# A change to a kernel

A Trainium2 kernel in Tile. Each change is traced through the code before it is run; then its result is given, and at the end why.

## The inputs

From the reference program:

~~~python
D_MODEL = 1024
BATCH = 1
SEQ = 2048
DEPTH = 1
N_META = 16
BLOCK = 128
PAD = BLOCK - N_META
HEAD_DIM = 64
SB_HEADS = 8
SB_WIDTH = SB_HEADS * HEAD_DIM
SWA_Q_HEADS = 16
SWA_KV_HEADS = 2
SWA_GROUP = SWA_Q_HEADS // SWA_KV_HEADS
SWA_WIDTH = SWA_Q_HEADS * HEAD_DIM
SWA_KV_WIDTH = SWA_KV_HEADS * HEAD_DIM
WINDOW = 128
ROPE_THETA = 10000.0
RMS_EPS = 1e-6
SPLITS = (SB_WIDTH, SB_WIDTH, SB_WIDTH, SWA_WIDTH, SWA_KV_WIDTH, SWA_KV_WIDTH, SB_WIDTH, SWA_WIDTH, D_MODEL, D_MODEL)
IN_COLS = sum(SPLITS)
kernel_name = "hybrid_stickbreak_swa_sink_gated"
_drawn_inputs = setup_inputs
def setup_inputs(seed: int = 0) -> dict:
    key = jax.random.key(seed)
    ks = jax.random.split(key, 10)
    f32 = jnp.float32
    x = jax.random.normal(ks[0], (BATCH, SEQ, D_MODEL), f32)
    meta_tokens = jax.random.normal(ks[1], (N_META, D_MODEL), f32)
    norm_gain = 1.0 + 0.02 * jax.random.normal(ks[2], (DEPTH, D_MODEL), f32)
    w_in = jax.random.normal(ks[3], (DEPTH, D_MODEL, IN_COLS), f32) * D_MODEL ** -0.5
    w_branch_sb = jax.random.normal(ks[4], (DEPTH, SB_WIDTH, D_MODEL), f32) * SB_WIDTH ** -0.5
    w_branch_swa = jax.random.normal(ks[5], (DEPTH, SWA_WIDTH, D_MODEL), f32) * SWA_WIDTH ** -0.5
    w_out = jax.random.normal(ks[6], (DEPTH, D_MODEL, D_MODEL), f32) * D_MODEL ** -0.5
    attn_sinks = jax.random.normal(ks[7], (DEPTH, SWA_Q_HEADS), f32)
    final_norm_gain = 1.0 + 0.02 * jax.random.normal(ks[8], (D_MODEL,), f32)
    return {"x": x, "meta_tokens": meta_tokens, "norm_gain": norm_gain, "w_in": w_in,
            "w_branch_sb": w_branch_sb, "w_branch_swa": w_branch_swa, "w_out": w_out,
            "attn_sinks": attn_sinks, "final_norm_gain": final_norm_gain}
def setup_inputs(seed=0):
    import zlib
    import numpy as np
    out = dict(_drawn_inputs(seed))
    spreads = {}
    factors = {'meta_tokens': 4.942, 'norm_gain': 8.0, 'attn_sinks': 8.0, 'final_norm_gain': 3.0}
    for name, (base, spread) in spreads.items():
        noise = np.random.default_rng([zlib.crc32(name.encode()), seed]).standard_normal(out[name].shape)
        drawn = base * np.exp(spread * noise) if base else spread * noise
        out[name] = __import__('jax').numpy.asarray(drawn.astype(out[name].dtype))
    for name, factor in factors.items():
        out[name] = (out[name] * factor).astype(out[name].dtype)
    return out
~~~

## The kernel

This version passes the check below. Parts that the changes do not touch are left out, as marked.

~~~python
from contextlib import ExitStack
import concourse.bass as bass
import concourse.tile as tile
from concourse import mybir
from concourse._compat import with_exitstack
F32 = mybir.dt.float32
F32R = mybir.dt.float32r
I32 = mybir.dt.int32
AF = mybir.ActivationFunctionType
ALU = mybir.AluOpType
AX = mybir.AxisListType
PSUM = bass.MemoryType.PSUM
# ... lines 13 to 15 left out
KT = D // P
# ... lines 17 to 33 left out
FAST = 16
IDLE = 13
PLAIN = 2
C_SBQ, C_SBK, C_SBV, C_SWQ, C_SWK, C_SWV, C_SBZ, C_SWZ, C_GSB, C_GSW = (
    0, 512, 1024, 1536, 2560, 2688, 2816, 3328, 4352, 5376)
def f32(ap):
    return ap.bitcast(F32)
@with_exitstack
def tile_kernel(ctx, tc, x, xt, meta, metat, gain, w_in, w_sb, w_sw, w_out, sinks, fgain,
                cost, sint, ident_c, sel_c, out):
    nc = tc.nc
    V, A, G, T = nc.vector, nc.scalar, nc.gpsimd, nc.tensor
# ... lines 46 to 48 left out
    cp = ctx.enter_context(tc.tile_pool(name="const", bufs=1, side="left"))
# ... lines 50 to 77 left out
    qd = [[dram(f"qd{p}_{g}", [2, P, GT], F32R) for g in range(4)] for p in range(4)]
    kd = [[dram(f"kd{p}_{g}", [2, P, GT + (NM if g == 3 else 0)], F32R) for g in range(4)] for p in range(4)]
    vd = [[dram(f"vd{p}_{g}", [2, P, 4, P], F32R) for g in range(4)] for p in range(4)]
    zs = [[dram(f"zs{p}_{g}", [P, GT]) for g in range(4)] for p in range(4)]
    zw = [[dram(f"zw{p}_{g}", [P, GT]) for g in range(4)] for p in range(8)]
    gs = [[dram(f"gs{p}_{g}", [P, GT]) for g in range(4)] for p in range(8)]
    gw = [[dram(f"gw{p}_{g}", [P, GT]) for g in range(4)] for p in range(8)]
    od = [[dram(f"od{p}_{g}", [2, P, GT]) for g in range(4)] for p in range(4)]
    ow = [[dram(f"ow{p}_{g}", [P, GT]) for g in range(4)] for p in range(8)]
# ... lines 87 to 103 left out
        V.scalar_tensor_tensor(l, acc, scale, f32(h), op0=ALU.mult, op1=ALU.subtract)
# ... lines 105 to 111 left out
        V.tensor_tensor(t, r, r, op=ALU.mult)
        V.tensor_tensor(t, t, ssq, op=ALU.mult)
        V.tensor_scalar(t, t, -0.5, 1.5, op0=ALU.mult, op1=ALU.add)
        V.tensor_tensor(r, r, t, op=ALU.mult)
    clock = [0.0]
    def weave(main, side, ratio, credit=0.0):
        for c in main:
            clock[0] += c
            credit = min(credit + c * ratio, 6.0)
            while credit > 0:
                n = next(side, None)
# ... lines 123 to 133 left out
    def drain(*gens):
        for _ in chain(*gens):
            pass
    wp = ctx.enter_context(tc.tile_pool(name="w", bufs=1, side="right"))
# ... lines 138 to 140 left out
        raw = wp.tile([P, KT, P], F32, tag="raw", name="raw", bufs=2)[:, :w.shape[2], :]
        DMA(raw, w[c0 // P])
        return raw
    def weights(c0, w=w_in, raw=None, split=split, keep=True):
# ... lines 145 to 147 left out
        wh, wl = (wp.tile([P, KT, P], F32R, tag=t, name=t, bufs=3)[:, :n, :] for t in ("wh", "wl"))
# ... lines 149 to 153 left out
        raw = load(c0, w) if raw is None else raw
# ... lines 155 to 157 left out
        kept[key] = [dram(f"{t}_{w.name}_{c0}", [P, n, P], F32R) for t in "hl"]
# ... lines 159 to 165 left out
    def rings():
        lp = cst.enter_context(tc.tile_pool(name="cl", bufs=1, side="left"))
# ... lines 168 to 178 left out
        V.tensor_tensor(a, a, b, op=ALU.mult)
        h, l = ring(), ring()
        A.copy(h, a)
        V.tensor_tensor(l, a, f32(h), op=ALU.subtract)
# ... lines 183 to 188 left out
        V.tensor_tensor(t, h, l, op=ALU.mult)
        h, l = h.bitcast(F32R), l.bitcast(F32R)
        A.copy(h, t)
        V.tensor_tensor(l, t, f32(h), op=ALU.subtract)
# ... lines 193 to 195 left out
        V.tensor_tensor(l, t, f32(h), op=ALU.subtract)
    def slots(tiles):
        it = iter(tiles)
# ... lines 199 to 201 left out
    def outputs_blocks(blk, away, k, ga, gb, ring, stg, free):
        names = "b11", "b21", "t1", "b22"
# ... lines 204 to 206 left out
        for name, kk, g in (("b11", k, ga), ("b21", k + HK, ga), ("t1", k, gb), ("b22", k + HK, gb)):
# ... lines 208 to 210 left out
        b11, b21, b12, b22 = (stg() for _ in names)
        for t, name in zip((b11, b21, b12, b22), names):
# ... lines 213 to 218 left out
        V.tensor_tensor(t3, b22, b12, op=ALU.subtract)
        V.tensor_tensor(b12, b12, b11, op=ALU.subtract)
        part_split(*blk["t1", k], b12)
        part_split(*blk["b22", k], b22)
        V.tensor_tensor(b22, b22, b12, op=ALU.subtract)
        V.tensor_tensor(b21, b21, b22, op=ALU.subtract)
        for name, t in (("t2", b22), ("t3", t3), ("t4", b21)):
# ... lines 226 to 230 left out
    def quarters(raw):
        return raw[:, :HK], raw[:, HK:]
    def fill(*srcs):
        w = [wp.tile([P, KT, P], F32R, tag=t, name=t, bufs=3) for t in ("wh", "wl")]
        parts = [[t[:, i * HK:(i + 1) * HK] for t in w] for i in range(2)]
# ... lines 236 to 247 left out
        V.tensor_tensor(r, low[0], low[1], op=ALU.add)
        V.tensor_tensor(q, r, one[0], op=ALU.subtract)
        yield
        w = fill(r, q)
        V.tensor_tensor(q, one[1], q, op=ALU.subtract)
        V.tensor_tensor(r, one[0], low[0], op=ALU.subtract)
# ... lines 254 to 257 left out
        V.tensor_tensor(r, low2[0], low2[1], op=ALU.add)
        V.tensor_tensor(q, r, two[0], op=ALU.subtract)
        yield
        w = fill(r, low[1])
        V.tensor_tensor(r, two[1], q, op=ALU.subtract)
        yield w
        w = fill(q, r)
        V.tensor_tensor(q, two[0], low2[0], op=ALU.subtract)
        yield w
        yield fill(q, low2[1])
    def branch_by_pairs(groups, blk, ahead, part, bank, new, gate_of, before, during, early):
        ga, gb = groups
        n, m = iter(range(14)), iter(range(14))
        def product(acc, w, name, start=False, stop=False):
            wh, wl = w
            for k in range(HK):
# ... lines 274 to 276 left out
                T.matmul(acc, lhsT=wl[:, k, :], rhs=h, start=False, stop=stop and k == HK - 1, skip_group_check=True)
# ... lines 278 to 285 left out
        def close(d, z, w):
            gt = gate_of(d, ga)
            product(z, w, "t4", stop=True)
            t = part[d, ga] = new(d, ga)
            V.tensor_tensor(t, z, gt, op=ALU.mult)
# ... lines 291 to 295 left out
        rest = lambda: None
        for c in (0, 4):
# ... lines 298 to 302 left out
            rest()
            if c:
                before(next(n))
                acc = bank()
# ... lines 307 to 313 left out
            if not c:
                acc = bank()
# ... lines 316 to 318 left out
            acc = bank()
# ... lines 320 to 322 left out
            x = bank()
# ... lines 324 to 329 left out
            product(x, w[0], "b22", stop=True)
# ... lines 331 to 335 left out
            x = bank()
# ... lines 337 to 342 left out
            close(a + 1, za, w[1])
# ... lines 344 to 348 left out
            product(x, w[1], "b22", stop=True)
# ... lines 350 to 354 left out
            rest = lambda d=b + 1, z=zb, w=w[1]: close(d, z, w)
        return rest
    def finish(ringl, blk, away, blocks, ahead):
        cp = cst.enter_context(tc.tile_pool(name="wb", bufs=1, side="right"))
        banks = iter(range(1 << 30))
        loaded = [None]
        def bank():
            return ps("gzt"[next(banks) % 3])
# ... lines 363 to 366 left out
        for tag, shape, n in (("ssq", [P, 2, 2], 4), ("rs", [P, 2], 4), ("nwt", [P, 4], 2)):
            for _ in range(n):
# ... lines 369 to 391 left out
        def next_half(ga, gb):
# ... lines 393 to 395 left out
            def open_outputs(k):
                for name in names[:2 if k == 1 else 3]:
                    blk[name, k] = spare.pop() if spare else ringl(), ringl()
                if k == 1:
                    blk["t1", k] = [small("a", AB).bitcast(F32R) for _ in range(2)]
                a = [small("a", AB) for _ in range(2)]
                for ts, kk, g in ((blk["b11", k], k, ga), (blk["b21", k], k + HK, ga), (blk["t1", k], k, gb), (a, k + HK, gb)):
                    for t, src in zip(ts, (ow, zw)):
# ... lines 404 to 408 left out
            def outputs_a(k, a):
# ... lines 410 to 415 left out
                send("b22", k, p22)
# ... lines 417 to 424 left out
            def outputs_b(k, a):
                p22, _, p11, p21, t1 = a
# ... lines 427 to 490 left out
            low.extend(squarish(small("a", AB)) for _ in range(2))
            for i, t in enumerate(low):
                DMA(t, w_sw[1][:, i * HK:(i + 1) * HK])
# ... lines 494 to 496 left out
            with tc.issue_after(last_x[0]):
                for name in ("t2", "b22"):
                    for k in range(HK):
                        fetch((name, k), ringr)
            yield
            late_splits(*(("t2", k) for k in range(HK)))
            late_splits(*(("b22", k) for k in range(2)))
# ... lines 504 to 508 left out
        for half, groups in enumerate(halves):
            part, merged, wo = {}, {}, {}
            def out_weights(k, ch, later=None):
# ... lines 512 to 516 left out
                low_part = lambda: V.tensor_tensor(l, raw, f32(h), op=ALU.subtract)
                if later is None:
                    low_part()
                else:
                    later.append(low_part)
# ... lines 522 to 542 left out
            def other_branch(k, g, ring):
# ... lines 544 to 549 left out
                a, b, c = (small("a", AB) for _ in range(3))
# ... lines 551 to 558 left out
            def before(n):
# ... lines 560 to 562 left out
                if n == 0:
# ... lines 564 to 569 left out
                    else:
                        fetch_away([(t, k) for t in ("t3", "t4") for k in range(HK)], ringl)
# ... lines 572 to 605 left out
            def during(n):
                if half and n == 0:
                    late_splits(("b22", 2), ("b22", 3))
                if half and n == 4:
                    outputs_left.pop()()
                if n in (1, 2, 3):
                    keys = sorted(away)
                    if half:
                        keys = [(t, k) for t in ("t3", "t4") for k in range(HK)]
# ... lines 615 to 624 left out
            rest = [branch_by_pairs(groups, blk, ahead, part, bank, new, gate_of, before, during, half == 1)]
# ... lines 626 to 631 left out
            for d, g in [(d, g) for ds in ([0, 1], *([d] for d in range(2, 8))) for g in groups for d in ds]:
                if d not in ws_of:
                    ws_of[d] = weights(d * P, w_sb)
                acc = bank()
                project(acc, ws_of[d], [osb[k, g] for k in range(4)])
                for f in rest:
                    f()
                rest = []
# ... lines 640 to 654 left out
            side = next_half(*halves[1]) if half == 0 else iter(())
            for g in groups:
                for t0 in range(0, 4, 2):
                    res, ssq, scaled_by = {}, {}, {}
                    pair = cp.tile([P, 2, 2], F32, tag="ssq", name="ssq2", bufs=4)
                    def normed(*ts, g=g, t0=t0, pair=pair, res=res):
                        a = ts[0] - t0
                        sums = pair[:, a:a + len(ts), 0]
                        V.tensor_tensor(sums, sums, pair[:, a:a + len(ts), 1], op=ALU.add)
                        rs = cp.tile([P, 2], F32, tag="rs", name="rs2", bufs=4)[:, :len(ts)]
                        rsqrt(rs, sums, cp)
                        for n, t in enumerate(ts):
# ... lines 667 to 675 left out
                    for ch, t in order if paired else sorted(order, key=lambda o: o[1]):
# ... lines 677 to 681 left out
                        ts = slice(t * P, (t + 1) * P)
# ... lines 683 to 688 left out
                        for i, c in enumerate((slice(0, GT // 2), slice(GT // 2, GT)) if last and ch else (slice(0, GT),)):
                            acc = bank()[:, :c.stop - c.start]
                            for k in range(KT):
                                (mh, ml), (wh, wl) = merged[k, g], wo[k, ch]
                                T.matmul(acc, lhsT=mh[:, ts], rhs=wh[:, c], start=k == 0, stop=False)
                                T.matmul(acc, lhsT=mh[:, ts], rhs=wl[:, c], start=False, stop=False)
                                T.matmul(acc, lhsT=ml[:, ts], rhs=wh[:, c], start=False, stop=k == KT - 1)
# ... lines 696 to 710 left out
                        if not ch or t == t0 or final or not paired:
                            next(side, None)
# ... lines 713 to 718 left out
                    if half and (g, t0) == (groups[0], 0):
                        hand.close()
                    if final:
                        outputs_left.append(lambda f=normed, t=t0: f(t + 1))
                    elif not end and paired:
                        normed(t0, t0 + 1)
                        next(side, None)
                    for t in (t0, t0 + 1):
                        row = g * GT + t * P
                        if end and t == 3:
                            s1 = sum_of
                            rs, u = (cp.tile([P, 1], F32, tag="rs", name="rs2", bufs=4) for _ in range(2))
# ... lines 731 to 742 left out
    xp = fst.enter_context(tc.tile_pool(name="x", bufs=1, side="right"))
    tp = fst.enter_context(tc.tile_pool(name="tmp", bufs=1, side="right"))
    xh, xl = {}, {}
    for tag, shape, n in (("ssq", [P, 2, 4], 3), ("rs", [P, 4], 2), ("rs8", [P, 8], 1), ("nwt", [P, 4], 2)):
        for _ in range(n):
            tp.tile(shape, F32, tag=tag, name=tag, bufs=n)
    def tmp(dt=F32, rows=P):
        return tp.tile([rows, GT], dt, tag="tmp", name="tmp", bufs=9)
    def ring_x(dt=F32):
        return tp.tile([P, GT], dt, tag="xs", name="xs", bufs=XS)
    def sums():
        return tp.tile([P, 2, 4], F32, tag="ssq", name="ssq", bufs=3)
    def squares(src, rows, n):
        ssq = sums()
        for i in range(n):
            for f in range(2):
                t = ring_x()
# ... lines 760 to 786 left out
    def prep(g, rs):
        x_tiles(g, g % 2)
        rb = rbs[g] = scale_rows(rs)
        for k in range(KT):
            t = ring_x()
            DMA(t, xt[g, k])
            drain(normal(g, k, t, rb))
    def prep_meta(rs):
        t = ring_x()[:, :KT * NM].rearrange("p (k t) -> p k t", k=KT)
        DMA(t, metat.rearrange("(k p) t -> p k t", p=P))
        rows = spread(rs, NM, 1)
        V.tensor_tensor(t, t, gn.unsqueeze(2).to_broadcast([P, KT, NM]), op=ALU.mult)
        V.tensor_tensor(t, t, rows.unsqueeze(1).to_broadcast([P, KT, NM]), op=ALU.mult)
# ... lines 800 to 803 left out
        wh, wl = w
# ... lines 805 to 822 left out
    def meta_cols(ms, bank="o"):
        tr = ps(bank)
        T.transpose(tr[:, :NM], ms, ident[:NM, :NM])
        return tr[:, :NM]
    def col_tile(w, g, use, first=False, bank="g", mbank="o"):
        acc = ps(bank)
        pm = None
        yield from gemm(acc, w, g, first)
        if first:
            pm = ps(mbank)
            gemm_meta(pm, w)
        use(g, acc, None if pm is None else meta_sum(pm))
        yield 0.65
    spare = [False]
    def low(acc):
        return acc.bitcast(F32R) if spare[0] else tmp(F32R)
    sums_back = []
    def sb_k(p):
        def use(g, acc, ms):
            h, l = tmp(F32R), low(acc)
# ... lines 843 to 845 left out
            if ms is not None:
                def later():
                    mc = meta_cols(sums_back[p] if p < 2 else ms, "t" if p < 2 else "o")
                    h, l = tmp(F32R)[:, :NM], tmp(F32R)[:, :NM]
# ... lines 850 to 854 left out
        return weights(C_SBK + p * P), use, True
    def sb_q(p):
        def use(g, acc, ms):
            h, l = tmp(F32R), low(acc)
# ... lines 859 to 861 left out
        return weights(C_SBQ + p * P), use, False
    def to_rows(acc, hv, lv):
        t = tmp()
# ... lines 865 to 874 left out
        V.tensor_tensor(lv, mv, f32(hv), op=ALU.subtract)
# ... lines 876 to 885 left out
    def sb_v(p):
        def use(g, acc, ms):
            t, d = tmp(), tmp()
# ... lines 889 to 891 left out
            def join(nxt):
                V.tensor_tensor(d[:, GT - 1:], nxt, t[:, GT - 1:], op=ALU.subtract)
                if g % 2 == 0:
                    A.copy(vn[:, p:p + 1], t[:, 0:1])
            def rows():
# ... lines 897 to 900 left out
                vt = [tmp(F32R).rearrange("p (b d) -> p b d", b=4) for a in range(2)]
# ... lines 902 to 907 left out
            def meta():
                mc = meta_cols(ms)
                m = tmp()
# ... lines 911 to 930 left out
        return weights(C_SBV + p * P), use, "back"
    def gate(c0, dst, silu):
        def use(g, acc, ms):
            e = tmp()
# ... lines 935 to 938 left out
        return weights(c0), use, False
    def tiles_by_tile(makes, groups, meta=False):
        for mk in makes:
            w, use, wants = mk()
            for n, g in enumerate(reversed(groups) if wants == "back" else groups):
                yield from lagged(col_tile(w, g, use, meta and wants and n == 0))
    def by_group(ts, groups):
        for g in groups:
            for w, use, _ in ts:
                yield from lagged(col_tile(w, g, use))
    def lagged(gen):
        for n, c in enumerate(gen):
            yield c
            if n in (2, 4, 6):
                flush({2: soon, 4: late, 6: pending}[n])
    waiting = []
# ... lines 955 to 960 left out
    def window(half, groups, sp):
# ... lines 962 to 966 left out
        for tag, shape, n in (("q", [P, 2, GT], QB), *((t, [P, 4, P], 1) for t in ("ph", "pl", "pm")), ("os", [P, 2, GT], 1)):
            for _ in range(n):
# ... lines 969 to 1001 left out
        def sw_k():
            def use(g, acc, ms):
                n = g - groups[0]
                t = tmp()
                rope(acc, ct[:, cols(n)], sn[:, cols(n)], t, tmp(), 1.0)
                then(lambda: put_k(t, n * GT, GT))
                if ms is not None:
                    def later():
                        t, u = (tmp()[:, :NM] for _ in range(2))
# ... lines 1011 to 1013 left out
            return weights(C_SWK), use, True
        def sw_v():
            def use(g, acc, ms):
# ... lines 1017 to 1026 left out
            return weights(C_SWV), use, True
        qs = {}
        def sw_q(p):
            def use(g, acc, ms):
                n = g - groups[0]
                t = tmp()
                rope(acc, ct[:, cols(n)], sn[:, cols(n)], t, tmp(), 0.125)
# ... lines 1034 to 1042 left out
            return weights(C_SWQ + p * P), use, False
# ... lines 1044 to 1071 left out
        def differences(kv, b):
            w = tmp()[:, :2 * P].rearrange("p (b d) -> p b d", b=2)
            V.tensor_tensor(w, f32(vv[:, b:b + 2, kv]), f32(vv[:, b + 1:b + 3, kv]), op=ALU.subtract)
            t = tmp()[:, :P].rearrange("p (b d) -> p b d", b=2)
            V.tensor_tensor(t, w[:, :, 0:64], w[:, :, 64:], op=ALU.add)
            d = ring_x(F32R).rearrange("p (n b d) -> p n b d", n=2, b=2)
# ... lines 1078 to 1096 left out
        def values(s, g, i, st):
# ... lines 1098 to 1109 left out
            t = tmp(rows=64)
# ... lines 1111 to 1141 left out
    def stick(groups, bp):
# ... lines 1143 to 1146 left out
        for tag, shape, n in (("q1", [P, GT], 2), ("q2", [P, GT], 2), ("v", [P, 4, P], 5), ("wh", [P, GT], 3), ("wl", [P, GT], 3),
                              ("k", [P, KW], 2), ("m", [P, 4, 2, NM], 2), ("mr", [P, 4, NM], 2)):
            for _ in range(n):
                bp.tile(shape, F32R, tag=tag, name=tag, bufs=n)
        av_todo = []
        mask = None
        if groups[0]:
            mask = bp.tile([P, RW], F32, name="mask")
# ... lines 1155 to 1158 left out
        def load_kv(h, g):
            p, a = divmod(h, 2)
            r = slice(64 * a, 64 * a + 64)
            if h not in kt:
                kt[h] = bp.tile([P, KW], F32R, tag="k", name="kt", bufs=2)
            for c in range(g, 4):
# ... lines 1165 to 1170 left out
                v = vc[h, c] = bp.tile([P, 4, P], F32R, tag="v", name="vc", bufs=5)
                DMA(v, vd[p][c][a])
        def load_q(h, g):
            p, a = divmod(h, 2)
            r = slice(64 * a, 64 * a + 64)
            q1 = bp.tile([P, GT], F32R, tag="q1", name="q1", bufs=2)
            q2 = bp.tile([P, GT], F32R, tag="q2", name="q2", bufs=2)
# ... lines 1178 to 1182 left out
        def row(h, g, n, j):
# ... lines 1184 to 1197 left out
            banks = [ps(tag) for tag, _, _ in pieces]
            for t, qt in enumerate(st["q"]):
                for z, (_, c, m) in zip(banks, pieces):
                    T.matmul(z[:, :m], lhsT=qt[:, j * P:(j + 1) * P], rhs=kt[h][:, k0 + c:k0 + c + m], start=t == 0, stop=t == 1)
            r = bp.tile([P, RW], F32, tag="row", name="row", bufs=12)
            for z, (_, c, m) in zip(banks, pieces):
# ... lines 1204 to 1213 left out
            if end:
                if j == 0:
                    st["mr"] = bp.tile([P, 4, NM], F32, tag="mr", name="mr", bufs=2)
                G.tensor_copy(st["mr"][:, j], r[:, w - NM:w])
        def turn(h, g, n, i):
# ... lines 1219 to 1225 left out
            wh = bp.tile([P, GT], F32R, tag="wh", name="wth", bufs=3)
            wl = bp.tile([P, GT], F32R, tag="wl", name="wtl", bufs=3)
            evac_split(wh[:, :m], wl[:, :m], tr[:, :m])
            av_todo.append((h, g, vc[h, g + n][:, i, :], wh[:, :m], wl[:, :m], n == 0 and i == 3, False))
        def split_meta(h, g):
            st = state[h, g]
            m = st["m"] = bp.tile([P, 4, 2, NM], F32R, tag="m", name="m", bufs=2)
# ... lines 1233 to 1242 left out
        def values():
# ... lines 1244 to 1248 left out
            n = wh.shape[1]
            for r in (wh, wl):
                if r is not None:
                    T.matmul(o[:, :n], lhsT=v, rhs=r, start=first and r is wh, stop=last)
            if last:
                p, a = divmod(h, 2)
                u = tmp()
                for j in range(4):
                    c = slice(j * P, (j + 1) * P)
                    A.activation(u[:, c], o[:, c], AF.Identity, bias=vfirst[a][:, p, g % 2 * 4 + j:g % 2 * 4 + j + 1])
                for n in range(2):
                    DMA(od[p][g][n][64 * a:64 * a + 64], u[64 * n:64 * n + 64])
            return 0.22 if wl is None else 0.43
        steps = [(h, g, n, j) for h in range(8) for g in reversed(groups) for n in range(4 - g) for j in range(4)]
        n = len(steps)
        turned = []
        for s in range(n + lt + 3):
            if s < n:
                row(*steps[s])
                yield 0.45 if s >= lt else 1.31
            t = s - lt
            if 0 <= t < n:
                turn(*steps[t])
                turned.append(s)
                yield 0.43
                h, g, step, i = steps[t]
                if g + step == 3 and i == 0:
                    split_meta(h, g)
                if g + step == 3 and i == 1:
                    turn_meta(h, g)
                    yield 0.11
                if g + step == i == 3:
                    av_todo.append((h, g, vm[:, h // 2, h % 2, :], wm[g % 2], None, False, True))
                    turned.append(s)
            while av_todo and turned[0] < s - 1:
                del turned[0]
                yield values()
    HK = KT // 2
    def put(hl, k, t):
        A.copy(hl[0][:, k, :], t)
        V.tensor_tensor(hl[1][:, k, :], t, f32(hl[0][:, k, :]), op=ALU.subtract)
    def part(g, k):
        return f32(xh[g][:, k, :]), f32(xl[g][:, k, :])
    def step_back(t, k, g, k1, g1, e):
        (h0, l0), (h1, l1) = part(g, k), part(g1, k1)
        V.tensor_tensor(t, h0, h1, op=ALU.subtract)
        V.tensor_tensor(e, l0, l1, op=ALU.subtract)
        V.tensor_tensor(t, t, e, op=ALU.add)
        return t
    def first_sums(ga, gb, short):
        return ([step_back(ring_x(), k, gb, k, ga, tmp()) for k in range(HK)],
                [step_back(short(), k + HK, gb, k, gb, tmp()) for k in range(HK - 1)])
    def combined(ga, gb, pool, short, firsts, thirds):
        t2, t3, t4 = [tuple(pool.tile([P, HK, GT], F32R, tag=f"{n}{s}", name=f"{n}{s}") for s in "hl")
                      for n in ("t2", "t3", "t4")]
        t1 = (xh[gb], xl[gb])
        def steps():
            rest = lambda: None
            for k, s in enumerate(firsts):
                (h21, l21), (h22, l22) = (part(g, k + HK) for g in (ga, gb))
                u, w = tmp(), tmp()
                V.tensor_tensor(u, h22, s, op=ALU.subtract)
                rest()
                V.tensor_tensor(u, u, l22, op=ALU.add)
                A.copy(t2[0][:, k, :], u)
                V.tensor_tensor(w, h21, u, op=ALU.subtract)
                V.tensor_tensor(w, w, l21, op=ALU.add)
                A.copy(t4[0][:, k, :], w)
                V.tensor_tensor(t2[1][:, k, :], u, f32(t2[0][:, k, :]), op=ALU.subtract)
                def rest(k=k, w=w):
                    V.tensor_tensor(t4[1][:, k, :], w, f32(t4[0][:, k, :]), op=ALU.subtract)
                yield
            rest()
        def last():
            more = [step_back(tmp(), k + HK, gb, k, gb, tmp()) for k in range(len(thirds), HK)]
            for k in range(HK):
                put(t1, k, firsts[k])
            for k, t in enumerate(thirds + more):
                put(t3, k, t)
        return t1, t2, t3, t4, steps(), last
# ... lines 1329 to 1334 stand in the diff
            bs = [short(), short(), tmp(), tmp()] + [ring_x() for k in range(HK)]
            for k in range(KT):
                DMA(bs[k], xt[gb, k])
            last = iter(())
            for k in range(KT):
                one = normal(gb, k, bs[k], rb)
                next(one)
                drain(last)
                last = one
                if k == HK - 1:
                    yield
            drain(last)
            yield
            lows = []
            def low_part(keep=0):
                if len(lows) > keep:
                    h, l, t = lows.pop(0)
                    V.tensor_tensor(l, t, f32(h), op=ALU.subtract)
# ... lines 1353 to 1383 stand in the diff
            raws.append(load(c0))
            whole.append(weights(c0, raw=raws[-1]))
            yield
        a11, a12, a21, a22 = (r[:, j:j + HK, :] for r in raws for j in (0, HK))
        r1, r2, r3, r4 = (tmp().rearrange("p (k c) -> p k c", k=HK) for _ in range(4))
        s2, s1, s3, s4 = ([pool.tile([P, HK, P], F32R, tag="s" + i, name="s" + i, bufs=SB) for i in "hl"] for _ in range(4))
        V.tensor_tensor(r1, a21, a22, op=ALU.add)
        V.tensor_tensor(r2, r1, a11, op=ALU.subtract)
        if begin:
            A.copy(s2[0], r2)
            A.copy(s1[0], r1)
        V.tensor_tensor(r3, a11, a21, op=ALU.subtract)
        if begin:
            A.copy(s3[0], r3)
            V.tensor_tensor(s2[1], r2, f32(s2[0]), op=ALU.subtract)
        V.tensor_tensor(r4, a12, r2, op=ALU.subtract)
        if begin:
            A.copy(s4[0], r4)
        for (h, l), r in ((s2, r2), (s1, r1), (s3, r3), (s4, r4)):
            if not begin:
                A.copy(h, r)
            if r is not r2 or not begin:
                V.tensor_tensor(l, r, f32(h), op=ALU.subtract)
        (h1, l1), (h2, l2) = whole
        out.extend([(h1[:, :HK, :], l1[:, :HK, :]), (h1[:, HK:, :], l1[:, HK:, :]), (h2[:, HK:, :], l2[:, HK:, :]),
                    s1, s2, s3, s4])
    def sums_ahead(gs_, rs, short):
        ssqs = [sums() for _ in gs_]
        todo = [(g, ssq, i, f) for g, ssq in zip(gs_, ssqs) for i in range(4) for f in range(2)]
        while todo:
            for g, ssq, i, f in todo[:4]:
                t = ring_x()
                DMA(t, x[g * GT + i * P:g * GT + (i + 1) * P, f * GT:(f + 1) * GT])
                A.activation(t, t, AF.Square, accum_out=ssq[:, f, i:i + 1])
            del todo[:4]
            yield
        t, u = (short()[:, :8] for _ in range(2))
        for n, ssq in enumerate(ssqs):
            V.tensor_tensor(t[:, 4 * n:4 * n + 4], ssq[:, 0], ssq[:, 1], op=ALU.add)
        rsqrt(rs, t, tp, t=u)
    def gate_pairs(ga, gb, pairs, pool, sums_x, nxt, ordered, along, between):
        t1, t2, t3, t4 = sums_x[:4]
        b11, b21 = ((xh[ga][:, j:j + HK, :], xl[ga][:, j:j + HK, :]) for j in (0, HK))
        b22 = xh[gb][:, HK:, :], xl[gb][:, HK:, :]
        banks = iter(range(1 << 30))
        def product(a, b):
            acc = ps("gzt"[next(banks) % 3])
            (wh, wl), (h, l) = a, b
            for k in range(HK):
                T.matmul(acc, lhsT=wh[:, k, :], rhs=h[:, k, :], start=k == 0, stop=False)
                T.matmul(acc, lhsT=wh[:, k, :], rhs=l[:, k, :], start=False, stop=False)
                T.matmul(acc, lhsT=wl[:, k, :], rhs=h[:, k, :], start=False, stop=k == HK - 1)
            return acc
        def add(t, acc, u):
            V.tensor_tensor(t, acc, u, op=ALU.add)
        def gate_out(dst, t, silu):
            if silu:
                e = tmp()
                A.activation(e, t, AF.Sigmoid)
                V.tensor_tensor(t, t, e, op=ALU.mult)
            else:
                A.activation(t, t, AF.Sigmoid)
            DMA(dst, t)
        for n, ((_, cdst, csilu), (_, ddst, dsilu)) in enumerate(pairs):
            a11, a12, a22, s1, s2, s3, s4 = nxt
            end = n + 1 == len(pairs)
            if n and not end:
                nxt = []
                drain(pair_weights(pairs[n + 1][0][0], pairs[n + 1][1][0], pool, nxt))
            p, u, v, w = (tmp() for _ in range(4))
            A.copy(p, product(a11, b11))
            more = product(a12, b21)
            add(u, product(s2, t2), p)
            add(p, more, p)
            if not n:
                nxt = []
                ordered()
                drain(pair_weights(pairs[1][0][0], pairs[1][1][0], pool, nxt))
            gate_out(cdst[ga], p, csilu)
            next(along, None)
            if end:
                between()
            p3 = product(s4, b22)
# ... lines 1467 to 1487 left out
    with (tc.tile_pool(name="start", bufs=1, side="left") as bp,
# ... lines 1489 to 1497 left out
        def wide(g, i):
            t = bp.tile([P, D], F32, tag="row0", name="row0", bufs=3)
# ... lines 1500 to 1503 left out
        def products(g, n, tag):
            accs[g, n] = ps(tag)
            drain(gemm(accs[g, n], ts[n][0], ("u", g), low_last=(g, n) == (g0, 0)))
        def meta_product(n):
            pm = ps("o")
            gemm_meta(pm, ts[n][0])
            ms[n] = meta_sum(pm)
        def scaled(g, n, rb):
            t = tmp()
# ... lines 1513 to 1522 left out
        def by_halves(wh, wl, raw):
# ... lines 1524 to 1526 left out
            def rest():
                A.copy(wh[:, b], raw[:, b])
                G.tensor_tensor(wl[:, b], raw[:, b], f32(wh[:, b]), op=ALU.subtract)
            second.append(rest)
# ... lines 1531 to 1534 left out
        raw = wp.tile([P, KT, P], F32, tag="raw", name="raw", bufs=2)
        raws.extend(bp.tile([P, GT], F32, tag="raw0", name="raw0", bufs=KT) for k in range(KT))
# ... lines 1537 to 1540 left out
        ts = [sbt[0]()]
# ... lines 1542 to 1547 left out
        ts.append(sbt[2]())
        DMA(ident, ident_c)
        ssm = squares(meta, NM, 1)
        ts.append(sbt[1]())
# ... lines 1552 to 1555 left out
        def blocks(g):
            r = slice(g * GT + 3 * P, (g + 1) * GT)
            ts = [(wide(g, i), i, 0) for i in range(3)] + [(ring_x(), 3, f) for f in range(2)]
            for t, i, f in ts[3:]:
                DMA(t, x[r, f * GT:(f + 1) * GT])
            return ts
        for t, i, f in blocks(g0):
            square(t, ssq0, i, f)
        drain(metas)
        rs = scales(ssq0, P, 4)
        products(g0, 2, "z")
        xh["u", g1] = bp.tile([P, KT, GT], F32R, tag="uh", name="uh")
        xl["u", g1] = bp.tile([P, KT, GT], F32R, tag="ul", name="ul")
        for k in range(KT):
            unscaled(g1, k, bp.tile([P, GT], F32, tag="raw1", name="raw1", bufs=4) if k < 4 else tmp())
        rb0 = scale_rows(rs, bp.tile([P, GT], F32, tag="rb0", name="rb0"))
        products(g1, 0, "z")
        x_tiles(g0, 0)
        todo = blocks(g1)
        raw2 = [load(c) for c in (C_SWK, C_SWV)]
        for k, t in put_off:
            DMA(k, t)
        del put_off[:]
        x_tiles(g1, 1)
        new = []
        outs = {}
        def last_weights(n):
            c = (C_SWK, C_SWV)[n]
            ready[c] = weights(c, raw=raw2[n])
        for k in range(0, KT, 2):
            if k == 4:
                outs[g0, 0] = scaled(g0, 0, rb0)
            if k == 6:
                hsplit[0] = False
                outs[g0, 1] = scaled(g0, 1, rb0)
                rs = scales(ssq1, P, 4, mid=lambda: last_weights(0))
            in_turns(*(normal(g0, j, raws[j], rb0) for j in (k, k + 1)))
            if k == 2:
                meta_product(0)
            for t, i, f in todo[:2]:
                square(t, ssq1, i, f)
            del todo[:2]
        last_weights(1)
        products(g1, 1, "o")
        meta_product(2)
        products(g1, 2, "t")
        rb1 = scale_rows(rs)
        vsplit[0] = False
        for k in range(4):
            new.append(ring_x())
            DMA(new[k], xt[g1, k])
        raw = load(C_SWQ)
        pair = wp.tile([P, KT, P], F32, tag="raw", name="raw", bufs=2).rearrange("p k c -> p (k c)")
        for k in (4, 5):
            new.append(pair[:, (k - 4) * GT:(k - 3) * GT])
            DMA(new[k], xt[g1, k])
        ready[C_SWQ] = weights(C_SWQ, raw=raw)
        spare[0] = True
        outs[g0, 2] = scaled(g0, 2, rb0)
        for n in range(3):
            ts[n][1](g0, outs[g0, n], ms[n])
        for n in range(3):
            outs[g1, n] = scaled(g1, n, rb1)
        for n in range(3):
            ts[n][1](g1, outs[g1, n], None)
        spare[0] = False
        for k in range(0, KT, 2):
            in_turns(*(normal(g1, j, new[j], rb1) for j in (k, k + 1)))
            if k == 0:
                for j in (6, 7):
                    new.append(ring_x())
                    DMA(new[j], xt[g1, j])
                for n in (0, 2):
                    DMA(msd[n // 2], ms[n])
    held = pending[:]
    del pending[:]
    for half, groups in enumerate(halves):
        gts = [lambda spec=spec: gate(*spec) for spec in specs[half]]
        if half == 1:
            with tc.tile_pool(name="fast1", bufs=1, side="left") as bp:
                byhand, hand = ExitStack(), ExitStack()
                byhand.enter_context(tc.manual_schedule(engines={mybir.EngineType.DVE}))
# ... lines 1638 to 1659 stand in the diff
            begun = []
            few = 2 if m else 3
            vsplit[0] = True
            sw_k, sw_v, sw_q, attend, ending, sel = window(half, groups, sp)
            if m:
                late_consts(sel)
                for j, t in put_off:
                    DMA(j, t)
                put_off = None
                queue.close()
            q = [[lambda p=p: sw_q(p) for p in (2 * s, 2 * s + 1)] for s in range(4)]
            steps = [(s, g) for s in range(4) for g in groups]
            if m:
                (wk, use_k, _), (wv, use_v, _), (wq, use_q, _) = sw_k(), sw_v(), sw_q(0)
                hold[0] = True
                drain(col_tile(wk, g0, use_k), col_tile(wv, g0, use_v), col_tile(wq, g0, use_q, bank="z"))
                flush(waiting)
                drain(lagged(col_tile(wk, g1, use_k, True, "o", "t")))
                hold[0] = False
                meta_k = pending[:]
                del pending[:]
                drain(col_tile(wv, g1, use_v, True, "z", "t"))
                pending.append(lambda: flush(waiting))
                back = tp.tile([P, GT], F32, tag="rb", name="back", bufs=1)
                for i in range(2):
                    sums_back.append(back[:NM, i * P:(i + 1) * P])
                    DMA(sums_back[i], msd[i])
                hand.close()
                vsplit[0] = False
                drain(tiles_by_tile(q[0][1:], groups[:1]))
                vsplit[0] = True
                late.extend(meta_k)
                pending.append(lambda: pending.extend(held))
            else:
                for mk, gs_ in ((sw_k, groups), (sw_v, groups), *((f, groups[:1]) for f in q[0])):
                    w, use, _ = mk()
                    for g in gs_:
                        drain(lagged(col_tile(w, g, use, bank=("g", "z")[len(begun) % 2])))
                        begun.append(g)
            drain(tiles_by_tile(sbt[3:4], groups, m))
            main = chain(*[chain(tiles_by_tile(q[s], [g]), tiles_by_tile(sbt[3 + j:4 + j], groups, m))
                           for j, (s, g) in enumerate(steps) if j], tiles_by_tile([sbt[11], *gts[:few]], groups, m))
            side = attend()
            weave(main, side, 4 * 2.15 / 20.8 * SR[half])
            ending.append(1)
            drain(side)
            flush_all()
        if half == 0:
            mid = ExitStack()
            tt = mid.enter_context(tc.tile_pool(name="mid", bufs=1, side="left"))
            short = lambda: tt.tile([P, GT], F32, tag="tt", name="tt", bufs=3)
            early = first_sums(*groups, short)
        with tc.tile_pool(name=f"sb{half}", bufs=1, side="left") as bp:
            hsplit[0] = vsplit[0] = False
            side = stick(groups, bp)
            drain(tiles_by_tile(gts[few:few + 1], groups))
            rest = 28 - FAST - PLAIN if half == 0 else 14
            cost_sb = 8 * sum(4 * (4 - g) for g in groups) * 1.31 + 16 * 0.33 + LT[half] * 0.86
            ratio = cost_sb / ((rest - few - 1) * 10.4)
            weave(tiles_by_tile(gts[few + 1:rest], groups), side, ratio)
            if half == 0:
                hsplit[0] = vsplit[0] = True
                plain = [mk() for mk in gts[rest:rest + 2]]
            drain(side)
        if half == 0:
            with tc.tile_pool(name="fast", bufs=1, side="left") as bp:
                pairs = list(zip(specs[0][-FAST::2], specs[0][-FAST + 1::2]))
                sums_x = combined(*groups, bp, short, *early)
                byhand = ExitStack()
                byhand.enter_context(tc.manual_schedule(engines={mybir.EngineType.DVE}))
                with tc.manual_schedule(engines={mybir.EngineType.Activation}):
                    for n in range(PLAIN):
                        w, use, _ = plain[n]
                        for g in groups:
                            next(sums_x[4])
                            if n + 1 == PLAIN and g == groups[1]:
                                drain(first_pair)
                            drain(lagged(col_tile(w, g, use)))
                        if n + 2 < PLAIN:
                            plain.append(gts[rest + n + 2]())
                        elif n + 2 == PLAIN:
                            nxt = []
                            first_pair = pair_weights(pairs[0][0][0], pairs[0][1][0], bp, nxt, True)
                            next(first_pair)
                    drain(sums_x[4])
                    sums_x[5]()
                rs = tp.tile([P, 8], F32, tag="rs8", name="rs", bufs=1)
                rs0, rs1 = rs[:, :4], rs[:, 4:]
                gate_pairs(*groups, pairs, bp, sums_x, nxt, byhand.close, sums_ahead(halves[1], rs, short),
                           lambda: prep(halves[1][0], rs0))
                hsplit[0] = False
        else:
            ringl = rings()
            blk, away = {}, {}
            def pieces():
                made = [ringl(F32) for _ in range(43)]
# ... lines 1756 to 1758 left out
                its = [outputs_blocks(blk, away, k, *halves[0], ring, ring_x, tmp) for k in range(HK)]
                next(its[0])
                yield
                for k in range(HK):
                    if k + 1 < HK:
                        next(its[k + 1])
                    next(its[k])
                    if k == 2:
                        for i, t in enumerate(low):
                            DMA(t, w_sw[1][:, i * HK:(i + 1) * HK])
# ... lines 1769 to 1780 left out
            side = pieces()
            byhand = ExitStack()
            byhand.enter_context(tc.manual_schedule(engines={mybir.EngineType.Activation, mybir.EngineType.DVE}))
            next(side)
            made_w = [gts[rest]()]
            for mk in (*gts[rest + 1:], None):
                if mk:
                    made_w.append(mk())
                w, use, _ = made_w.pop(0)
                for g in groups:
                    drain(lagged(col_tile(w, g, use)))
                    next(side)
            A.preload_act_table_set("natural_log_exp_and_others")
            byhand.close()
    fst.close()
    finish(ringl, blk, away, blocks[0], ahead)
    cst.close()
# ... lines 1798 to 1837 left out
~~~

## The check

Each version is built for the chip and then run in the instruction-level simulator with its race detector on. The run must end, and the outputs must be finite and agree with the reference within bounds. A version can fail by a data race, a semaphore race, a deadlock, NaN or inf, wrong values, a read of memory that it has not written, or a refusal by the build. The simulator fills memory that was never written with NaN and refuses most reads of bytes that still belong to an earlier tile. Tile gives a tile its slot at its first write; tiles of one tag take their slots in the order in which the code first writes them, while other ready work may be reordered; a deadlock over slots is found when the kernel is built. The race detector takes semaphore waits and drains, with what follows from them, as order. Queue order serves between TensorE's matmuls and transposes, except in the row-tile case below; on another engine it does not order a compute instruction's write after an earlier compute instruction's read, whatever the distance. It also counts as data races, when nothing orders them, two engines on one PSUM bank and 32-partition quadrant, reads included; two matmuls from different row tiles of one tiling mode into one bank and quadrant; and two Pool instructions in which different Q7 cores both read or both write the same 16 partitions, the cores being counted from each operand's start partition. A wait on an engine's compute instruction covers its earlier compute instructions. Most reads of SBUF or PSUM bytes last written under another tensor's name are refused, padding included.

## Change 1, to the kernel above

~~~diff
--- before.py
+++ after.py
@@ -1329,6 +1329,7 @@
     def combined_anew(ga, gb, rs, pool, short):
         ts = [tuple(pool.tile([P, HK, GT], F32R, tag=f"{n}{s}", name=f"{n}{s}") for s in "hl")
               for n in ("t1", "t2", "t3", "t4")]
+        put_by = []
         def steps():
             x_tiles(gb, gb % 2)
             rb = scale_rows(rs, short())
@@ -1353,31 +1354,29 @@
             def high_part(n, k, t):
                 h, l = (p[:, k, :] for p in ts[n])
                 A.copy(h, t)
-                lows.append((h, l, t))
+                (lows if n % 2 else put_by).append((h, l, t))
             for k in range(HK):
                 (h11, l11), (h21, l21) = part(ga, k), part(ga, k + HK)
                 b12, b22 = bs[k], bs[k + HK]
                 a, c = tmp(), tmp()
                 V.tensor_tensor(a, b22, b12, op=ALU.subtract)
                 V.tensor_tensor(b12, b12, h11, op=ALU.subtract)
+                high_part(2, k, a)
                 low_part()
                 V.tensor_tensor(b12, b12, l11, op=ALU.subtract)
-                high_part(2, k, a)
-                low_part(1)
                 high_part(0, k, b12)
+                low_part()
                 V.tensor_tensor(b22, b22, b12, op=ALU.subtract)
-                low_part(2)
+                high_part(1, k, b22)
                 yield
                 V.tensor_tensor(c, h21, b22, op=ALU.subtract)
-                high_part(1, k, b22)
-                low_part(2)
                 V.tensor_tensor(c, c, l21, op=ALU.add)
                 high_part(3, k, c)
                 yield
             while lows:
                 low_part()
             yield
-        return (*ts, steps())
+        return (*ts, put_by, steps())
     def pair_weights(c, d, pool, out, begin=False):
         raws, whole = [], []
         for c0 in (c, d):
@@ -1638,22 +1637,27 @@
                 hand.enter_context(tc.manual_schedule(engines={mybir.EngineType.Activation}))
                 vsplit[0] = True
                 ts = [mk() for mk in sbt[:3]]
-                *sums_x, side = combined_anew(*groups, rs1, bp, short)
+                *sums_x, late_lows, side = combined_anew(*groups, rs1, bp, short)
                 pairs = list(zip(gsw[::2], gsw[1::2]))
                 nxt = []
                 side = chain(side, pair_weights(pairs[0][0][0], pairs[0][1][0], bp, nxt, True))
                 next(side)
                 ts.append(gts.pop(0)())
-                many = iter((1, 2, 2, 1, 2, 2, 2, 2))
+                many = iter((1, 2, 1, 2, 2, 2, 1, 2))
+                banks = iter("gzgzgzgz")
                 for tiles in (ts[:3], ts[3:]):
                     for g in groups:
                         for w, use, _ in tiles:
-                            drain(lagged(col_tile(w, g, use)))
+                            drain(lagged(col_tile(w, g, use, bank=next(banks))))
                             for _ in range(next(many)):
                                 next(side, None)
                 drain(side)
+                def rest():
+                    for h, l, t in late_lows:
+                        V.tensor_tensor(l, t, f32(h), op=ALU.subtract)
+                    byhand.close()
                 hand.close()
-                gate_pairs(*groups, pairs, bp, sums_x, nxt, byhand.close, iter(()), lambda: None)
+                gate_pairs(*groups, pairs, bp, sums_x, nxt, rest, iter(()), lambda: None)
             mid.close()
         with tc.tile_pool(name=f"swa{half}", bufs=1, side="left") as sp:
             m = half == 0
~~~

### Trace

1. Diff walk.
 - Hunk 1 adds `put_by = []` inside `combined_anew`.
 - Hunk 2 sends `(h, l, t)` of t1 and t3 (n = 0, 2) to `put_by` and those of t2 and t4 (n = 1, 3) to `lows`. It reorders the Vector and Scalar work for each k and returns `put_by` before `steps()`. It touches tag "tmp" (bufs=9), tag "tt" (bufs=3), "xs", and the low halves of t1 and t3.
 - Hunk 3 unpacks `late_lows`, changes `many`, gives the eight column tiles alternating PSUM tags "g" and "z", and passes `rest` as `ordered`. `rest` issues the eight late subtractions and then calls `byhand.close()`.

2. Unpacking. The return is `(*ts, put_by, steps())`, six values. `*sums_x, late_lows, side` leaves four in `sums_x`. `gate_pairs` takes `sums_x[:4]` and in the printed lines uses t1 to t4 only. The list is filled while `side` runs, and `drain(side)` comes before `rest` is called, so `late_lows` then has 4 × 2 = 8 entries. This closes.

3. Are the low halves of t1 and t3 written before their first read? In pair 0 the calls are `product(a11, b11)`, `product(a12, b21)`, `product(s2, t2)`, then `ordered()`. b11 and b21 are slices of xh/xl of `ga`, and t2 is n = 1, whose low parts are flushed by `while lows: low_part()`. t1 and t3 appear in none of these. `p3 = product(s4, b22)` and the left-out products come after `ordered()`. In the printed lines the write comes first in code, so Tile tracks the dependency. This closes.

4. The arithmetic for each k. Old: a = b22−b12; b12 −= h11; b12 −= l11; b22 −= b12; c = h21−b22+l21. New: the same formulas in the same order. Could a held `t` be overwritten before its late read? `a` is never rewritten. `b12` is final when `high_part(0, k, b12)` is called, and it is only read by `V.tensor_tensor(b22, b22, b12, ...)` afterwards. b22 is final at `high_part(1, k, b22)`. The values agree.

5. `lows` by hand. k=0: both `low_part()` calls find it empty; then b22_0 and c_0 are appended. k=1: the first call pops b22_0, the second pops c_0; then b22_1 and c_1 are appended. k=3: it pops b22_2 and c_2, then appends b22_3 and c_3, which the closing loop flushes. So each c lives for about one trip.

6. Which slots do the late reads hold? `bs = [short(), short(), tmp(), tmp()] + [ring_x() for k in range(HK)]`, with HK = KT // 2 = 4. b12 for k = 0..3 is bs[0..3]: two "tt" and two "tmp". `a` is one "tmp" for each k: four. All eight are read by `V.tensor_tensor(l, t, f32(h), op=ALU.subtract)` inside `rest`, so none of them can be released before that. That is 4 + 2 = 6 of the 9 "tmp" slots, held from their first writes to `rest`. The "tt" slots: bs[0], bs[1] and the `scale_rows(rs, short())` row make three of three; no further `short()` call is seen in this block. Before the change the low parts were popped within about a trip, and all were done at the end of `steps`.

7. Which "tmp" tiles are written between `steps` and `rest`? `side = chain(side, pair_weights(..., True))`, and `drain(side)` precedes `gate_pairs`, so the whole body of `pair_weights` is issued before `rest`. Yields by hand: `steps` has 1 at k == HK−1, 1 after `drain(last)`, 8 in the loop and 1 at the end, 11 in all. `pair_weights` yields twice after its loads, and its body runs on the 14th `next`. One `next(side)` comes before the tiles, and `many` sums to 1+2+1+2+2+2+1+2 = 13. So the body comes after the eighth column tile, with the six slots still held.

8. The body of `pair_weights`: `r1, r2, r3, r4 = (tmp().rearrange(...) for _ in range(4))`, four tiles of tag "tmp". With `begin` true the Vector order is: write r1; write r2 (reads r1); write r3; `s2[1]` from r2; write r4 as `a12 − r2`; then the loop's low parts of s1 (reads r1), s3 (reads r3) and s4 (reads r4).

9. Is a slot free at the write of r4? r1 is still owed to the low part of s1, which comes after r4. r2 is an input of the write of r4 itself. r3 is still owed to the low part of s3, after r4. So r1, r2 and r3 are live: 6 + 3 = 9 slots taken of `bufs=9`. r4 is a tenth. One of the nine has to be released first.

10. Could Tile pull a late subtraction ahead to free a slot? The operands of the `rest` subtractions are ready early. But `byhand.enter_context(tc.manual_schedule(engines={mybir.EngineType.DVE}))` is entered before this work, and it is closed only by `byhand.close()` at the end of `rest`, after the eight subtractions. Under it the Vector engine follows code order, and both the write of r4 and the late subtractions are Vector instructions inside the same context. The write of r4 stands first. The low parts of s1 and s3, which would release r1 and r3, also stand behind it on Vector. No other engine is a remaining reader: the Scalar copies `A.copy(s2[0], r2)`, `A.copy(s1[0], r1)` and `A.copy(s3[0], r3)` finish without releasing any of the three, since a Vector reader remains for each.

11. The cycle is therefore closed: the write of r4 waits for a "tmp" slot; each of the nine slots waits for a Vector reader that is the r4 instruction itself or stands behind it. Did the passing code have this? There the six had been read at the end of `steps`, so r1 to r4 needed four of nine. The count agrees with `bufs=9` there and exceeds it by one here, before any tile of the last gate or column evacuation is counted.

12. Might an earlier point block first? At k=3 the held tiles are a0 to a3, bs[2], bs[3] and c, seven, leaving two for column-tile evacuations such as `h, l = tmp(F32R), low(acc)`. Which generators `sbt[:3]` holds is left out. `sb_v` takes `t, d` and more in `rows`, so it may block sooner; that would be the same class of failure.

13. The remaining places. `next(banks)` is drawn 2 × 3 + 2 × 1 = 8 times from "gzgzgzgz", so there is no exhaustion. `bank` is a parameter of `col_tile`, and "z" is a tag used elsewhere with full tiles. Each low subtraction has three SBUF operands of full [P, GT] shape, all starting at partition 0, so the Trainium skill's rule about two SBUF inputs in one quadrant holds. In `gate_pairs`, p and u are written before `ordered()`, two more "tmp" that would fit beside six; that place alone would not block.

14. Weighing. The values, unpacking, bank tags and write-before-read order hold. The fault is the slot demand: six "tmp" tiles held to `rest` and four needed at once by `pair_weights`, ten against nine, with Vector order fixed by hand. It does not depend on timing, and a deadlock over slots is found when the kernel is built. The forecast is a deadlock, at the write of r4 or earlier.

Verdict before the run: it deadlocks (chance of passing: 4 in 100).

### Result

The version deadlocked.

~~~text
DeadlockException: Deadlock detected!
Tile wh_9598 (needed by I-9600, InstDMACopy from kernel.py::47) is waiting for a slot of tag 'wh' (without tag= or offset=, a tile's tag is its name) of pool 'w' (bufs=3); all of that tag's slots are held by wh_9411, wh_9497, wh_9503.
Tile wl_9599 (needed by I-9601, InstDMACopy from kernel.py::47) is waiting for a slot of tag 'wl' (without tag= or offset=, a tile's tag is its name) of pool 'w' (bufs=3); all of that tag's slots are held by wl_9412, wl_9498, wl_9504.
Tile raw_9501 (needed by I-9502, InstDMACopy from kernel.py::47) is waiting for a slot of tag 'raw' (without tag= or offset=, a tile's tag is its name) of pool 'w' (bufs=2); all of that tag's slots are held by raw_9375, raw_9495.
Tile tmp_9418 (needed by I-9434, InstTensorTensor from kernel.py::1398) is waiting for a slot of tag 'tmp' (without tag= or offset=, a tile's tag is its name) of pool 'tmp' (bufs=9); all of that tag's slots are held by tmp_9063, tmp_9064, tmp_9167, tmp_9210, tmp_9255, tmp_9300, tmp_9415, tmp_9416, tmp_9417.
If the tiles on a line above must be live at the same time, raise bufs= for their tag or give some of them another tag.
  line 1838, in kernel: with tile.TileContext(nc, schedule_with_timeline_sim=True) as tc:
~~~

## Trying a fix

Steps 6 to 11 found it. tmp_9418, needed by I-9434, is `r4`; tmp_9415 to tmp_9417 are `r1` to `r3`; the other six holders are the late sources. The wh, wl and raw lines follow. Reading `r1` for `s1[1]` before `r4` frees the slot, keeping all eight subtractions late.

~~~diff
--- before.py
+++ after.py
@@ -1396,4 +1396,5 @@
             A.copy(s3[0], r3)
             V.tensor_tensor(s2[1], r2, f32(s2[0]), op=ALU.subtract)
+            V.tensor_tensor(s1[1], r1, f32(s1[0]), op=ALU.subtract)
         V.tensor_tensor(r4, a12, r2, op=ALU.subtract)
         if begin:
@@ -1402,5 +1403,5 @@
             if not begin:
                 A.copy(h, r)
-            if r is not r2 or not begin:
+            if not begin or r is r3 or r is r4:
                 V.tensor_tensor(l, r, f32(h), op=ALU.subtract)
         (h1, l1), (h2, l2) = whole
~~~

At the write of `r4` the six late sources, `r2` and `r3` hold eight of nine slots, so `r4` fits. `A.copy(s1[0], r1)` already stands ahead, so the moved subtraction closes no cycle, and the "sl" tiles keep their order of first writes. Afterwards `p` and `u` make eight with the six. The demand now reaches exactly nine, and a second wait in the left-out lines of `gate_pairs` remains the main risk; a pass is likely. Chance of passing: 80 in 100.

The patched version passed the check.

The patch cures the fault: the simulator accepted it with all eight late subtractions kept, though nothing was run on a chip. `r4` now stands behind s1's low subtraction wherever `begin` is true, so also in the first half's call. The pass also bears out the sentence "The wh, wl and raw lines follow": the patch adds no slot to those tags, and their waits went with that of `r4`. How each of them hangs on `r4` rests partly on the left-out lines of `weights`. The count still leaves no spare "tmp" slot.

## Why change 1 failed

A tile's slot is free again only after the tile's last access, read or write. Where one engine's order is fixed by hand, a first write must not need a slot whose last readers are that write itself or stand behind it on the same engine. The rule comes from the code's `bufs=9` and `manual_schedule`, and the message bears it out.

Before the change, the late sources had been read by the end of `steps`, so the four tiles of `pair_weights` found room.

On a chip. The build stops while the instructions are being ordered, so no program exists and nothing reaches a chip.

The trace in hindsight. The forecast of a deadlock was right. Step 9 decided it, on the counts of steps 6 and 8 and the fixed Vector order of step 10. The 14 calls of `next(side)` in step 7 recount as 1 + 13, with the body reached on the last.

Step 12's doubt that column tiles block sooner rested on left-out lines. The message settles it, since the only "tmp" tile waiting is r4's. Step 10 already named the low part of s1 behind r4, which is the order that the patched version changes.

To carry over. When a change postpones the last read of tiles from a shared tag, count the slots still held at every later burst of first writes to that tag before the postponed reads, and check whether a manual schedule or a data dependency keeps every read that would free a slot behind the write that needs it.
